# A change to a kernel

A Trainium2 kernel in Tile. Each change is traced through the code before it is run; then its result is given, and at the end why.

## The inputs

From the reference program:

~~~python
D_MODEL = 1024
BATCH = 1
SEQ = 512
DEPTH = 2
GRID_W = 64
CTX_LEN = 256
N_MOD = 9
FFN_HIDDEN = 2816
NORM_EPS = 1e-6
ROPE_THETA = 10000.0
Q_BLOCK = 128
DIFF_HEADS = 4
DIFF_HD = 64
MLA_HEADS = 4
MLA_Q_RANK = 256
MLA_KV_RANK = 128
MLA_NOPE = 128
MLA_ROPE = 64
MLA_V = 128
MLA_SCALE = (MLA_NOPE + MLA_ROPE) ** -0.5
SSD_HEADS = 16
SSD_HD = 64
SSD_INNER = SSD_HEADS * SSD_HD
SSD_GROUPS = 4
SSD_STATE = 128
SSD_CONV = 5
SSD_CHUNK = 128
NA_HEADS = 8
NA_HD = 64
NA_WIN_R = 8
NA_WIN_C = 16
DIFF_W = DIFF_HEADS * 2 * DIFF_HD
MLA_OUT = MLA_HEADS * MLA_V
AB_SIZES = (DIFF_W, DIFF_W, DIFF_W, MLA_Q_RANK, MLA_KV_RANK, MLA_ROPE)
IN_AB = DIFF_W * 3 + MLA_Q_RANK + MLA_KV_RANK + MLA_ROPE
MIX_AB = DIFF_W + MLA_OUT
SSD_CONV_CH = SSD_INNER + 2 * SSD_GROUPS * SSD_STATE
NA_W = NA_HEADS * NA_HD
CD_SIZES = (SSD_INNER, SSD_CONV_CH, 2 * SSD_HEADS, NA_W, NA_W, NA_W)
IN_CD = SSD_INNER + SSD_CONV_CH + 2 * SSD_HEADS + 3 * NA_W
MIX_CD = SSD_INNER + NA_W
~~~

The reference program's inputs, by name, type and shape:

~~~text
x: float32 [1, 512, 1024]
c: float32 [1, 1024]
ctx: float32 [1, 256, 1024]
c_ctx: float32 [1024]
w_mod: float32 [2, 1024, 9216]
b_mod: float32 [2, 9216]
g_ffn1: float32 [2, 1024]
w_ffn1_in: float32 [2, 1024, 5632]
w_ffn1_out: float32 [2, 2816, 1024]
g_mix: float32 [2, 1024]
g_ffn2: float32 [2, 1024]
w_ffn2_in: float32 [2, 1024, 5632]
w_ffn2_out: float32 [2, 2816, 1024]
ab_w_in: float32 [1, 1024, 1984]
ab_lam_q1: float32 [1, 64]
ab_lam_k1: float32 [1, 64]
ab_lam_q2: float32 [1, 64]
ab_lam_k2: float32 [1, 64]
ab_g_subln: float32 [1, 128]
ab_g_q: float32 [1, 256]
ab_w_uq: float32 [1, 256, 768]
ab_g_kv: float32 [1, 128]
ab_w_ukv: float32 [1, 128, 1024]
ab_w_out: float32 [1, 1024, 1024]
cd_w_in: float32 [1, 1024, 4640]
cd_conv_w: float32 [1, 5, 2048]
cd_conv_b: float32 [1, 2048]
cd_dt_bias: float32 [1, 2, 16]
cd_a_log: float32 [1, 2, 16]
cd_d_skip: float32 [1, 2, 16]
cd_g_norm: float32 [1, 1024]
cd_rpb: float32 [1, 8, 15, 31]
cd_w_out: float32 [1, 1536, 1024]
g_final: float32 [1024]
~~~

## The kernel

This version passes the check below. Parts that the changes do not touch are left out, as marked.

~~~python
import math
from contextlib import ExitStack, nullcontext
import numpy as np
import concourse.bass as bass
import concourse.tile as tile
from concourse import mybir
F32 = mybir.dt.float32
F32R = mybir.dt.float32r
BF16 = mybir.dt.bfloat16
AF = mybir.ActivationFunctionType
ALU = mybir.AluOpType
AX = mybir.AxisListType
P = 128
D = 1024
KD = D // P
NX = 512
NC = 256
T = NX + NC
FF = 2816
NFT = FF // P
EPS = 1e-6
GRID_W = 64
SLOT = 774
NU = 39
STREAMS = ((0, 0, NX), (1, NX, NC))
FINE = ((0, 0, 256), (0, 256, 256), (1, NX, NC))
def fine(streams):
    return FINE if len(streams) == 2 else FINE[:2]
class Acc:
    def __init__(self, parts):
        self.parts = parts
    def at(self, m, c0, n):
        for (p0, ap) in self.parts:
            if p0 <= c0 and c0 + n <= p0 + ap.shape[-1]:
                return ap[:m, c0 - p0:c0 - p0 + n]
        raise AssertionError
    def pieces(self, total):
        out = []
        for (p0, ap) in self.parts:
            n = min(ap.shape[-1], total - p0)
            if n > 0:
                out.append((p0, n, ap[:, :n]))
        return out
MLA_SCALE = 192.0 ** -0.5
LAMBDA_INIT = 0.8 - 0.6 * math.exp(0.0)
ROT = [(i + 16) % 32 for i in range(32)]
CONST_COLS = 128 + 256 + 2 + 2
class Hybrid:
    def __init__(self, es, tc, a):
        self.tc, self.nc, self.a = tc, tc.nc, a
        pool = lambda n, b, **k: es.enter_context(tc.tile_pool(name=n, bufs=b, **k))
# ... lines 52 to 65 left out
    def u(self, n=T, dt=F32, name="u"):
        t = self.pu.tile([P, SLOT], dt, tag="u", name=name)
        return t[:, :n]
    def sm(self, n, name, bufs=None, dt=F32):
        k = {} if bufs is None else {"bufs": bufs}
        return self.psm.tile([P, n], dt, tag=f"sm_{name}", name=name, **k)
    def ps(self, name="ps"):
        return self.pps.tile([P, 1024], F32, tag="ps", name=name)
    def pb(self, name="pb"):
        return self.ppb.tile([P, 512], F32, tag="pb", name=name)
    def wraw(self, src):
        n = src.shape[-1]
        r = self.pwr.tile([P, 1024], F32, tag="wr", name="wraw")[:, :n]
        if self.held:
            self.held -= 1
            with self.tc.issue_after(self.gate.ins):
                self.nc.sync.dma_start(r, src)
        else:
            self.nc.sync.dma_start(r, src)
        return r
    def wload(self, src, pool=False):
        nc = self.nc
        n = src.shape[-1]
        r = self.wraw(src)
        H = self.pwh.tile([P, 1024], F32R, tag="wH", name="wH")[:, :n]
        L = self.pwh.tile([P, 1024], F32R, tag="wL", name="wL")[:, :n]
        nc.scalar.copy(H, r)
        (nc.gpsimd if pool else nc.vector).tensor_tensor(L, r, H.bitcast(F32), ALU.subtract)
        return H, L
    def wfeed(self, srcs):
        self.wsrcs.extend(srcs)
    def wahead(self, n):
        while len(self.wq) < n and self.wsrcs:
            self.wq.append(self.wload(self.wsrcs.pop(0)))
    def wtake(self, n):
        self.wahead(n)
        out, self.wq = self.wq[:n], self.wq[n:]
        return out
    def mm3(self, out, l, r, start, stop):
        mm = self.nc.tensor.matmul
        mm(out, l[0], r[0], start=start, stop=False)
        mm(out, l[0], r[1], start=False, stop=False)
        mm(out, l[1], r[0], start=False, stop=stop)
    def acc2(self, name):
        return Acc([(0, self.ps(name))])
    def acc2b(self, name):
        return Acc([(0, self.pb(name)), (NX, self.pb(name))])
    def accs(self, n, name):
        return [self.acc2(name) if i < 2 else self.acc2b(name) for i in range(n)]
    def proj_k(self, blocks, streams, rhs, nk, ready):
        for k in range(nk):
            next(ready)
            for acc, (WH, WL), w0, wk, m in blocks:
                lo = w0 + wk * k
                for (s, c0, n) in streams:
                    self.mm3(acc.at(m, c0, n), (WH[:, lo:lo + m], WL[:, lo:lo + m]),
                             (rhs[0][k][:, c0:c0 + n], rhs[1][k][:, c0:c0 + n]), k == 0, k == nk - 1)
    def proj(self, blocks, streams, rhs, nk, ks=None):
        for (s, c0, n) in streams:
            for k in ks or range(nk):
                for acc, (WH, WL), w0, wk, m in blocks:
                    lo = w0 + wk * k
                    self.mm3(acc.at(m, c0, n), (WH[:, lo:lo + m], WL[:, lo:lo + m]),
                             (rhs[0][k][:, c0:c0 + n], rhs[1][k][:, c0:c0 + n]), k == 0, k == nk - 1)
    def split(self, src, H, L, pool=False):
        nc = self.nc
        nc.scalar.copy(H, src)
        (nc.gpsimd if pool else nc.vector).tensor_tensor(L, src, H.bitcast(F32), ALU.subtract)
    def stacked(self, f, n, key, name):
        nc = self.nc
        S = [self.u(n, F32R, name + "S") for _ in range(2)]
        L = self.u(n, F32R, name + "L")
        for e in range(2):
            r, o = slice(64 * e, 64 * e + 64), slice(64 - 64 * e, 128 - 64 * e)
            nc.scalar.copy(S[e][r], f[r])
            nc.vector.tensor_tensor(L[r], f[r], S[e][r].bitcast(F32), ALU.subtract)
            nc.gpsimd.dma_start(S[e][o], (S[e] if key else L)[r])
        return S, L
    def score2(self, outs, q, k, qs, chunks):
        mm = self.nc.tensor.matmul
        for c0, ks in chunks:
            n = ks.stop - ks.start
            for e, out in outs:
                mm(out[:, c0:c0 + n], q[0][e][:, qs], k[0][e][:, ks], start=True, stop=False)
            for e, out in outs:
                r = slice(64 * e, 64 * e + 64)
                mm(out[:, c0:c0 + n], q[0][e][r, qs], k[1][r, ks], start=False, stop=True)
    def evac_split(self, src, H, L, scale=None):
        nc = self.nc
        if scale is None:
            nc.scalar.copy(H, src)
            nc.vector.tensor_tensor(L, src, H.bitcast(F32), ALU.subtract)
        else:
            nc.scalar.activation(H, src, AF.Identity, scale=scale)
            nc.vector.scalar_tensor_tensor(L, src, scale, H.bitcast(F32), ALU.mult, ALU.subtract)
    def tick(self, n):
        self.due += n
        while self.due >= 1 and self.bg:
            self.due -= 1
            self.bg.pop(0)()
        self.due = min(self.due, 1.0)
    def spawn(self, gen):
        if next(gen, self) is not self:
            self.active.append(gen)
    def step(self):
        stages = list(reversed(self.active))
        for g in stages:
            if next(g, self) is self:
                self.active.remove(g)
            self.fill_some(self.share / len(stages))
    def pipeline(self, items):
        for it in items:
            if callable(it):
                it()
            else:
                if it is not None:
                    self.active.append(it)
                self.step()
        while self.active:
            self.step()
    def fill_until(self, cond):
        while not cond():
            self.credit -= next(self.filler, 0.0)
# ... lines 189 to 201 left out
    def load(self):
        nc, a = self.nc, self.a
        c = self.pc
        self.cst = c.tile([P, CONST_COLS], F32, name="cst")
# ... lines 206 to 210 left out
        self.x = c.tile([P, KD, T], F32, name="x")
        self.bmod = c.tile([P, 2, 9, KD], F32, name="bmod")
        nc.scalar.dma_start(self.bmod, a["bmod"])
        self.gcol = c.tile([P, 7, KD], F32, name="gcol")
        nc.scalar.dma_start(self.gcol, a["gcol"])
        self.neghalf = c.tile([P, 8], F32, name="neghalf")
        nc.gpsimd.memset(self.neghalf, -0.5)
        self.mod = [c.tile([P, 9, KD, 2], F32, name=f"mod{l}") for l in range(2)]
        self.gsc = c.tile([P, 6, KD, 2], F32, name="gsc")
        self.half = c.tile([P, 4, KD, 2], F32, name="half")
    def load_small(self):
        nc, a, c = self.nc, self.a, self.pc
        self.absmall = c.tile([P, 8], F32, name="absmall")
        nc.scalar.dma_start(self.absmall, a["absmall"])
        self.convw = c.tile([P, 16, 6], F32, name="convw")
        nc.scalar.dma_start(self.convw, a["convw"])
        self.rows = c.tile([P, 3, 32], F32, name="rows")
        nc.scalar.dma_start(self.rows, a["cdrows"].unsqueeze(0).to_broadcast((P, 3, 32)))
    def load_x(self):
        for k in range(KD):
            self.nc.sync.dma_start(self.x[:, k], self.a["xT"][:, k])
    def silu_c(self):
        nc, a = self.nc, self.a
        cc = self.sm(KD * 2, "ccol", 1)
        nc.scalar.dma_start(cc, a["ccol"])
        self.sc = self.pc.tile([P, KD, 32], F32, name="sc")
        nc.gpsimd.memset(self.sc, 0.0)
        nc.scalar.activation(self.sc[:, :, 0:2], cc.rearrange("p (k s) -> p k s", s=2), AF.Silu)
    def silu_rows(self):
        nc, a = self.nc, self.a
        self.cb = []
        for s in range(2):
            row = []
            for h in range(2):
                t = self.u(512, name="cb")
                nc.scalar.dma_start(t, a["crow"][s:s + 1, h * 512:(h + 1) * 512].to_broadcast((P, 512)))
                nc.scalar.activation(t, t, AF.Silu)
                row.append(t)
            self.cb.append(row)
    def mod_load(self, dt):
        self.wmod[dt] = []
        for k0, nk in ((0, 3), (3, 3), (6, 2)):
            r = self.u(nk * 256, name="wmod")
            self.gate = self.nc.sync.dma_start(r, self.a["wmodA"][dt][:, k0 * 256:(k0 + nk) * 256])
            self.wmod[dt].append((k0, nk, r))
    def mod_first(self, dt):
        nc = self.nc
        acc = self.pb("modacc")
# ... lines 259 to 271 left out
    def gscale(self, l, which, dt=None):
        sl = slice(0, KD) if dt is None else slice(dt, dt + 1)
        n = sl.stop - sl.start
        gi = which * 2 + l
        ns = 1 if l == 1 and which == 2 else 2
        self.nc.vector.scalar_tensor_tensor(
            self.gsc[:, gi, sl, :ns], self.mod[l][:, 3 * which + 1, sl, :ns], 1.0,
            self.gcol[:, gi, sl].unsqueeze(2).to_broadcast([P, n, ns]), ALU.add, ALU.mult)
    def half_scale(self, l, which):
        i = l * 2 + which
        ns = 1 if l == 1 and which == 1 else 2
        self.nc.vector.tensor_scalar(self.half[:, i, :, :ns], self.mod[l][:, 2 + 6 * which, :, :ns], 0.5, None, ALU.mult)
# ... lines 284 to 287 left out
        acc = self.sm(4, "modp", 4)
# ... lines 289 to 296 left out
    def queue_mods(self, l, js):
        self.silu_rows()
        both = lambda j: l == 0 or j < 5
        for j in js:
            for dt in range(KD):
                self.bg.append(lambda l=l, j=j, dt=dt: self.mod_block(l, j, dt, (0, 1) if both(j) else (0,)))
            if j % 3 == 1:
                self.bg.append(lambda l=l, j=j: self.gscale(l, j // 3))
            elif j in (2, 8):
                self.bg.append(lambda l=l, j=j: self.half_scale(l, j // 6))
# ... lines 307 to 321 left out
    def spread(self, r, n):
        bc = self.pb("bc") if n <= 512 else self.ps("bc")
        for t in range(n // P):
            self.nc.tensor.transpose(bc[:, t * P:(t + 1) * P], r[:, t:t + 1].to_broadcast([P, P]), self.ident)
        return bc[:, :n]
    def norm_begin(self, apart):
        self.acc = self.u(T, name="acc")
        self.sql = self.u(T, name="sql") if apart else None
    def norm_add(self, k, c0, n):
        nc = self.nc
        x, sl = self.x[:, k, c0:c0 + n], slice(c0, c0 + n)
        if k == 0:
            nc.scalar.activation(self.acc[:, sl], x, AF.Square)
        elif k == KD - 1 and self.sql is not None:
            nc.scalar.activation(self.sql[:, sl], x, AF.Square)
        else:
            sq = self.u(n, name="sq")
            nc.scalar.activation(sq, x, AF.Square)
            nc.vector.tensor_tensor(self.acc[:, sl], self.acc[:, sl], sq, ALU.add)
    def norm_next(self, l, which, streams):
        self.nrm = (l, which, fine(streams))
        self.hH = self.hL = None
        self.stats = {}
    def norm_stat(self, ci):
        s, c0, n = self.nrm[2][ci]
        self.stats[ci] = self.rstd((self.acc,) if self.sql is None else (self.acc, self.sql), c0, n, D, EPS)
    def norm_apply(self, ci):
# ... lines 349 to 363 left out
        def scaled(k):
            ts[k] = self.u(n, name="nt")
            nc.vector.scalar_tensor_tensor(ts[k], self.x[:, k, c0:c0 + n], self.gsc[:, gidx, k, s:s + 1], bc, ALU.mult, ALU.mult)
        for k in range(2):
            scaled(k)
        for k in range(KD):
            t, shift = ts.pop(k), self.mod[l][:, shift_j, k, s:s + 1]
            H, L = self.hH[k][:, c0:c0 + n], self.hL[k][:, c0:c0 + n]
# ... lines 372 to 388 left out
    def norm_first(self):
# ... lines 390 to 394 left out
        def scaled(k):
            t = self.u(T, name="nt")
            for (s, c0, n) in STREAMS:
                self.mark = nc.vector.scalar_tensor_tensor(t[:, c0:c0 + n], self.x[:, k, c0:c0 + n], self.gsc[:, 0, k, s:s + 1],
                                                           bc[:, c0:c0 + n], ALU.mult, ALU.mult)
            return t
        def ready():
# ... lines 402 to 405 left out
            for k in range(KD):
# ... lines 407 to 415 left out
                for (s, c0, n) in STREAMS:
                    H = self.hH[k][:, c0:c0 + n]
# ... lines 418 to 421 left out
    def resid(self, acc, d, ch, scal, norm):
        s, c0, n = ch
        xs = self.x[:, d, c0:c0 + n]
        self.nc.vector.scalar_tensor_tensor(xs, acc.at(P, c0, n), scal[:, d, s:s + 1], xs, ALU.mult, ALU.add)
        if norm and n == 256 and d >= KD - 3:
            self.norm_add(d, c0, n)
# ... lines 428 to 459 left out
    def ffn_feed(self, l, which):
        win, wout = self.a[f"win{l}{which}"], self.a[f"wout{l}{which}"]
        f0 = 0
        for nf in (8, 7, 7):
            self.wfeed([win[2 * f0 + j] for j in range(2 * nf)])
            self.wfeed([wout[d][:, f0 * P:(f0 + nf) * P] for d in range(KD)])
            f0 += nf
    def ffn(self, l, which, streams, rate, norm, feed, ready=None):
# ... lines 468 to 471 left out
        for gi, nf in enumerate((8, 7, 7)):
# ... lines 473 to 476 left out
            while i < len(order):
                head = gi == 0 and i == 0
                take = order[i:i + (3 if head else 1)]
                i += len(take)
                if head and ready is not None:
                    next(ready)
                accs = self.accs(len(take), "pgu")
                with self.tc.issue_after(self.mark.ins) if head and ready is not None else nullcontext():
                    blocks = [(acc, w, 0, P, P) for acc, w in zip(accs, self.wtake(len(take)))]
                if not head:
                    self.wahead(1)
                if head and ready is not None:
                    self.proj_k(blocks, streams, (self.hH, self.hL), KD, ready)
                    self.held = 6
# ... lines 491 to 494 left out
                if head:
                    self.wahead(1)
                    if ready is not None:
                        self.queue_mods(0, range(2, 9))
                for acc, (f, half) in zip(accs, take):
                    if half == 0:
                        s = pend[f] = self.u(n, name="sg")
                        for (c0, w, ap) in acc.pieces(n):
                            nc.scalar.activation(s[:, c0:c0 + w], ap, AF.Silu)
                    else:
                        g = pend.pop(f)
                        for (c0, w, ap) in acc.pieces(n):
                            nc.vector.tensor_tensor(g[:, c0:c0 + w], g[:, c0:c0 + w], ap, ALU.mult)
                        H, L = self.u(n, F32R, "gH"), self.u(n, F32R, "gL")
                        self.split(g, H, L, pool=True)
                        gH.append(H)
                        gL.append(L)
                    self.tick(self.rate)
            if gi == 2:
                feed()
            self.out_proj(nf, (gH, gL), streams, self.half[:, 2 * l + which], norm if gi == 2 else None)
            f0 += nf
    def rope(self, acc, dst, scale):
        nc = self.nc
        for (c0, n, ap) in acc.pieces(T):
            nc.scalar.activation(dst[:, c0:c0 + n], ap, AF.Copy, scale=scale)
        rot = self.u(NX, name="rot")
        nc.vector.stream_shuffle(rot, dst[:, :NX], mask=ROT)
        nc.vector.tensor_tensor(rot, rot, self.rsin, ALU.mult)
        nc.vector.tensor_tensor(dst[:, :NX], dst[:, :NX], self.rcos, ALU.mult)
        nc.vector.tensor_tensor(dst[:, :NX], dst[:, :NX], rot, ALU.add)
    def rope_split(self, src, scale, name, put):
        f = self.u(T, name="ropef")
        self.rope(src, f, scale)
        yield
        put(self.stacked(f, T, name == "k", name))
    def softmax_parts(self, ps, cols):
        nc = self.nc
        nm = self.sm(1, "nm")
        nc.vector.tensor_reduce(nm, ps[:, :cols], op=ALU.max, axis=AX.X, negate=True)
        p = self.u(cols, name="p")
        s = self.sm(1, "psum")
        nc.scalar.activation(p, ps[:, :cols], AF.Exp, bias=nm, scale=1.0, accum_out=s)
        r = self.sm(1, "rsum")
        nc.vector.reciprocal(r, s)
        return p, r, s
    def transposes(self, src, n, out):
        for t in range(n):
            self.nc.tensor.transpose(out[:, t * P:(t + 1) * P], src[:, t * P:(t + 1) * P], self.ident)
    def head_values(self, vp, t, out):
        nc = self.nc
        for hd in range(4):
            src = vp[:, hd * P:(hd + 1) * P]
            if (hd + t) % 2:
                nc.vector.tensor_copy(out[hd][:, t], src)
            else:
                nc.scalar.copy(out[hd][:, t], src)
    def key_chunks(self, qt):
        return ((0, NX), (NX, NC)) if qt < 4 else ((NX, NC),)
    def mixer_ab(self):
        nc, a = self.nc, self.a
        h = (self.hH, self.hL)
        rt = self.u(NX, name="rcos")
        nc.sync.dma_start(rt, a["rope"][:, 0])
        self.rcos = rt
        rt = self.u(NX, name="rsin")
        nc.sync.dma_start(rt, a["rope"][:, 1])
        self.rsin = rt
        small = self.absmall
# ... lines 564 to 572 left out
        nlam = self.pc.tile([P, 1], F32, name="nlam")
        nc.vector.scalar_tensor_tensor(nlam, le[:, 1:2], LAMBDA_INIT, le[:, 0:1], ALU.subtract, ALU.subtract)
        def block(i):
            w = self.wtake(1)[0]
            self.wahead(1)
            p = self.acc2("pq")
            self.proj([(p, w, 0, P, P)], STREAMS, h, KD)
            return p
        qk = {}
        def head_block(hd, which, acc=None):
            put = lambda v: qk.__setitem__((hd, which), v)
            acc = block(2 * hd + which) if acc is None else acc
            yield from self.rope_split(acc, 1.0 if which else 0.125, "qk"[which], put)
        cat = [None] * 8
        nc.vector.tensor_scalar(small[:, 4:5], small[:, 0:1], 1.0 - LAMBDA_INIT, None, ALU.mult)
        def to_cat(o, gcol, idx):
            H, L = self.u(T, F32R, "catH"), self.u(T, F32R, "catL")
            for (_, c0, n) in STREAMS:
                pt = self.pb("pt")
                self.transposes(o[:, c0:c0 + n], n // P, pt)
                self.evac_split(pt[:, :n], H[:, c0:c0 + n], L[:, c0:c0 + n], gcol)
            cat[idx] = (H, L)
        def turned(p, n):
            at = self.u(n * P, name="at")
            for t0 in range(0, n, 4):
                m = min(4, n - t0)
                pt = self.pb("pt")
                self.transposes(p[:, t0 * P:], m, pt)
                nc.scalar.copy(at[:, t0 * P:(t0 + m) * P], pt[:, :m * P])
            return at
        def pv(at, kts, v, hd):
            po = self.pb("po")
            for i, kt in enumerate(kts):
                nc.tensor.matmul(po[:, :P], at[:, i * P:(i + 1) * P], v[hd][:, kt],
                                 start=i == 0, stop=i == len(kts) - 1)
            return po[:, :P]
        ods, sss = {}, {}
        def diff(hd, qt):
# ... lines 611 to 615 left out
            kts = range(6) if qt < 4 else range(4, 6)
            n = len(kts)
            off = kts[0] * P
            qs = slice(qt * P, (qt + 1) * P)
# ... lines 620 to 645 left out
        def mla(hd, qt):
# ... lines 647 to 651 left out
            kts = range(6) if qt < 4 else range(4, 6)
            n = len(kts)
            off = kts[0] * P
            qs = slice(qt * P, (qt + 1) * P)
# ... lines 656 to 668 left out
            if qt == 5:
                yield
                to_cat(o, None, 4 + hd)
        half_w = lambda half: lambda d: a["wabo"][d][:, half * 512:(half + 1) * 512]
        half_rhs = lambda half: ([c[0] for c in cat[4 * half:4 * half + 4]], [c[1] for c in cat[4 * half:4 * half + 4]])
        self.wfeed([a["wabqk"][3]] + [a["wabv"][i] for i in range(4)] + [a["wabqk"][i] for i in range(4, 12)]
                   + [a["wuq"][0], a["wukv"], a["wuq"][1]])
        accs = self.accs(3, "pq")
        self.head([(acc, w, 0, P, P) for acc, w in zip(accs, self.wtake(3))])
        items = [head_block(i // 2, i % 2, acc) for i, acc in enumerate(accs)] + [head_block(1, 1)]
        vd = [self.u(T, name="vh").rearrange("p (t e) -> p t e", e=P) for _ in range(4)]
        def values():
# ... lines 681 to 694 left out
            yield
        items.append(values())
        items.append(lambda: self.start_fill(self.ab_fill(h, qk, small, lat)))
        for hd in range(4):
            items.append(lambda s=(2.5, 3.0, 3.0, 4.0)[hd]: self.set_share(s))
            items.append(lambda hd=hd: self.fill_until(lambda: (hd, 1) in qk))
            for qt in range(6):
                items.append(diff(hd, qt))
        items.append(lambda: self.set_share(0.8))
        for hd in range(4):
            items.append(lambda hd=hd: self.fill_until(lambda: len(lat.get("kn", ())) > hd))
            for qt in range(6):
                items.append(mla(hd, qt))
        items.append(lambda: self.fill_some(1000.0))
        self.pipeline(items)
        self.wfeed([half_w(i)(d) for i in range(2) for d in range(KD)])
        self.ffn_feed(0, 1)
        self.out_proj(4, half_rhs(0), STREAMS, self.mod[0][:, 5], None)
        self.out_proj(4, half_rhs(1), STREAMS, self.mod[0][:, 5], (0, 2, STREAMS))
    def start_fill(self, gen):
        self.filler, self.credit = gen, 0.0
    def set_share(self, s):
        self.share = s
    def quanta(self, blocks, streams, rhs, nk, quantum):
        done = 0.0
        for (_, c0, n) in streams:
            for k in range(nk):
                for acc, (WH, WL), w0, wk, m in blocks:
                    lo = w0 + wk * k
                    self.mm3(acc.at(m, c0, n), (WH[:, lo:lo + m], WL[:, lo:lo + m]),
                             (rhs[0][k][:, c0:c0 + n], rhs[1][k][:, c0:c0 + n]), k == 0, k == nk - 1)
                    done += 3 * n / 2400.0
                if done >= quantum:
                    yield done
                    done = 0.0
        if done:
            yield done
    def pieces(self, w, w0, wk, nk, rhs, quantum, evac):
        for (_, c0, n) in STREAMS:
            acc = self.pb("pf")
            done = 0.0
            for k in range(nk):
# ... lines 737 to 739 left out
                done += 3 * n / 2400.0
                if done >= quantum and k < nk - 1:
                    yield done
                    done = 0.0
            evac(c0, n, acc[:, :n])
            yield done
    def rope_x(self, dst):
        nc = self.nc
        rot = self.u(NX, name="rot")
        nc.vector.stream_shuffle(rot, dst[:, :NX], mask=ROT)
        nc.vector.tensor_tensor(rot, rot, self.rsin, ALU.mult)
        nc.vector.tensor_tensor(dst[:, :NX], dst[:, :NX], self.rcos, ALU.mult)
        nc.vector.tensor_tensor(dst[:, :NX], dst[:, :NX], rot, ALU.add)
    def ab_fill(self, h, qk, small, lat):
        nc = self.nc
        def take():
            w = self.wtake(1)[0]
            self.wahead(1)
            return w
        def projected(w, w0, nk, rhs, scale, rope, put, name):
            f = self.u(T, name="pf")
            def evac(c0, n, ap):
                nc.scalar.activation(f[:, c0:c0 + n], ap, AF.Copy, scale=scale)
                if rope and c0 == 0:
                    self.rope_x(f)
            yield from self.pieces(w, w0, P, nk, rhs, 1.2, evac)
            if name is None:
                put(f)
                return
            if name == "kr":
                H, L = self.u(T, F32R, name + "H"), self.u(T, F32R, name + "L")
                self.split(f, H, L)
                put((H, L))
            else:
                put(self.stacked(f, T, name == "k", name))
        for hd in (2, 3):
            for wh in range(2):
                yield from projected(take(), 0, KD, h, 1.0 if wh else 0.125, True,
                                     lambda v, key=(hd, wh): qk.__setitem__(key, v), "qk"[wh])
        raw = []
        for i in range(2):
            yield from projected(take(), 0, KD, h, 1.0, False, raw.append, None)
        def squares(fs):
            acc = self.u(T, name="lacc")
            nc.scalar.activation(acc, fs[0], AF.Square)
            for f in fs[1:]:
                sq = self.u(T, name="lsq")
                nc.scalar.activation(sq, f, AF.Square)
                nc.vector.tensor_tensor(acc, acc, sq, ALU.add)
            return acc
        def scaled(r, fs, gs):
            for (_, c0, n) in STREAMS:
                bc = self.spread(r[:, c0 // P:(c0 + n) // P], n)
                for f, g in zip(fs, gs):
                    nc.vector.scalar_tensor_tensor(f[:, c0:c0 + n], f[:, c0:c0 + n], g, bc, ALU.mult, ALU.mult)
        def parts(fs, key):
            lat[key] = ([], [])
            for f in fs:
                H, L = self.u(T, F32R, "latH"), self.u(T, F32R, "latL")
                self.split(f, H, L)
                lat[key][0].append(H)
                lat[key][1].append(L)
        acc = squares(raw[:2])
        yield from projected(take(), 0, KD, h, 1.0, False, raw.append, None)
        rq = self.rstd((acc,), 0, T, 256, EPS)
        acc = squares(raw[2:])
        kr = projected(take(), 0, KD, h, 1.0, True, lambda v: lat.__setitem__("kr", v), "kr")
        for i in range(2):
            yield next(kr)
# ... lines 809 to 814 left out
        scaled(rk, raw[2:], (small[:, 3:4],))
        yield from kr
        parts(raw[2:], "ckv")
        def evac_to(H, L, scale):
            return lambda c0, n, ap: self.evac_split(ap, H[:, c0:c0 + n], L[:, c0:c0 + n], scale)
        lat.update(qn=[], kn=[], qr=[], v=[self.u(T, name="vh").rearrange("p (t e) -> p t e", e=P) for _ in range(4)])
        wq, wkv, ckv = take(), take(), lat["ckv"]
        for t in range(6):
            vp = self.pb("pvm")
# ... lines 824 to 827 left out
        def query(b):
            H, L = self.u(T, F32R, "qnH"), self.u(T, F32R, "qnL")
            yield from self.pieces(wq, b * 256, P, 2, lat["cq"], 1.2, evac_to(H, L, MLA_SCALE))
            lat["qn"].append((H, L))
        for hd in range(4):
            if hd == 2:
                wq = take()
            yield from query(2 * (hd % 2))
            if hd % 2 == 0:
                yield from projected(wq, 256, 2, lat["cq"], MLA_SCALE, True, lat["qr"].append, "qr")
            H, L = self.u(T, F32R, "knH"), self.u(T, F32R, "knL")
            yield from self.pieces(wkv, hd * P, P, 1, ckv, 1.2, evac_to(H, L, None))
            lat["kn"].append((H, L))
    def mixer_cd(self):
# ... lines 842 to 845 left out
        dsum = self.pc.tile([P, 16], F32, name="dsum")
        nc.vector.tensor_tensor(dsum, rows[:, 2, 0:16], rows[:, 2, 16:32], ALU.add)
        yspill = self.pd.tile([KD, P, NX], F32, name="yspill")
        vspill = self.pd.tile([T, 512], F32, name="vspill")
        csd = self.pd.tile([4, 2, 16, P], F32, name="csd")
# ... lines 851 to 868 left out
        def tcol(t):
            return t * P if t < 4 else 514 + (t - 4) * P
        def tok_transposes(y, name):
            o = self.u(T, name=name)
            for t0, n in ((0, 4), (4, 2)):
                pt = self.pb("ptt")
                for t in range(n):
                    nc.tensor.transpose(pt[:, t * P:(t + 1) * P], y[:, tcol(t0 + t):tcol(t0 + t) + P], self.ident)
                nc.scalar.copy(o[:, t0 * P:(t0 + n) * P], pt[:, :n * P])
            return o
        grp = [{"x": [None, None]} for _ in range(4)]
        def take():
            w = self.wtake(1)[0]
            self.wahead(1)
            return w
        def xbc_done(g, kind, p):
            y = yield from conv(p, {"b": 8 + g, "x0": 2 * g, "x1": 2 * g + 1, "c": 12 + g}[kind], NX if kind == "c" else T, kind)
            if kind == "c":
                grp[g]["cT"] = y
                return
            yield
            o = tok_transposes(y, "tok")
            if kind == "b":
                grp[g]["bT"], grp[g]["b"] = y, o
            else:
                grp[g]["x"][int(kind[1])] = o
        def xbc(g, kind):
            p = self.acc2("pxbc")
            yield from self.quanta([(p, take(), 0, P, P)], STREAMS[:1] if kind == "c" else STREAMS, h, KD, 1.2)
            self.spawn(xbc_done(g, kind, p))
        def xbc_first(kinds):
            accs = self.accs(3, "pxbc")
            self.head([(acc, w, 0, P, P) for acc, w in zip(accs, self.wtake(3))])
            return [xbc_done(0, kind, acc) for kind, acc in zip(kinds, accs)]
        def gate(g):
            pz = self.ps("pz")
            for hf in range(2):
                w = take()
                for kk in range(4):
                    k = hf * 4 + kk
                    for t in range(4):
                        self.mm3(pz[:, t * 256:(t + 1) * 256],
                                 (h[0][k][:, t * P:(t + 1) * P], h[1][k][:, t * P:(t + 1) * P]),
                                 (w[0][:, kk * 256:(kk + 1) * 256], w[1][:, kk * 256:(kk + 1) * 256]),
                                 k == 0 and t % 2 == 0, k == KD - 1 and t % 2 == 1)
                    yield 1.3
            grp[g]["z"] = [self.u(512, name="z") for _ in range(2)]
# ... lines 916 to 922 left out
        tt = self.pc.tile([P, 192], F32, name="dtv")
        dtt = self.pc.tile([P, 192], F32, name="dtt")
        cs = self.pc.tile([P, 2, 6, 16], F32, name="cs")
        ecs = self.pc.tile([P, 2, 6, 16], F32, name="ecs")
        etot = self.pc.tile([P, 2, 6, 16], F32, name="etot")
        wst = self.pc.tile([P, 2, 6, 16], F32, name="wst")
        ldt = self.pc.tile([P, 192], F32, name="ldt")
        ldd = ldt.rearrange("p (t d c) -> p d t c", d=2, c=16)
        dtd = dtt.rearrange("p (t d c) -> p d t c", d=2, c=16)
        def dt_proj():
            p = self.acc2("pdt")
            yield from self.quanta([(p, take(), 0, 32, 32)], STREAMS, h, KD, 1.2)
            self.spawn(steps(p))
        def steps(p):
# ... lines 937 to 962 left out
            ea = self.u(32, name="ea")
            nc.sync.dma_start(ea, a["cdrows"][1:2].to_broadcast((P, 32)))
            nc.scalar.activation(ea, ea, AF.Exp)
            adt = self.u(192, name="adt")
# ... lines 967 to 990 left out
            for dr in range(2):
                nc.vector.tensor_copy(csT[32 * dr:32 * dr + 16], pct[32 * dr:32 * dr + 16, :])
                nc.sync.dma_start(csd[:, dr].rearrange("t h l -> h t l"),
                                  csT[32 * dr:32 * dr + 16].rearrange("h (t l) -> h t l", l=P))
        xcols = [self.x[:, k, NX:T] for k in range(KD)]
# ... lines 996 to 998 left out
        def states(g):
# ... lines 1000 to 1012 left out
            for i in range(5):
                for dr in range(2):
# ... lines 1015 to 1019 left out
                    if i == 0:
                        S = self.u(256, name="S")
                        nc.scalar.copy(S, pst[:, :256])
                    else:
                        S = xcols[4 * dr + ((i - 1) if dr == 0 else (4 - i))]
# ... lines 1025 to 1030 left out
        def chunk(g, t):
# ... lines 1032 to 1038 left out
            E = self.pe.tile([P, 1024], F32, tag="E", name="E")
            E4 = E.rearrange("p (d h l) -> p d h l", d=2, h=4)
            nc.sync.dma_start(E4, csd[t, :, hs(g), :].unsqueeze(0).to_broadcast((P, 2, 4, P)))
            yd = self.u(T, name="yd")
            for b in range(2):
# ... lines 1044 to 1061 left out
                nc.tensor.matmul(po[:, dr * 256:(dr + 1) * 256], cT[:, ts], xcols[4 * dr + t], start=True, stop=True)
            for hh in range(4):
                nc.tensor.matmul(py[:, hh * 64:(hh + 1) * 64], E4[:, 0, hh], xx[hh // 2][:, t, hh % 2],
                                 start=True, stop=True)
            nc.vector.tensor_tensor(yd[:, :512].rearrange("p (d h q) -> p d h q", d=2, h=4),
                                    po.rearrange("p (d h q) -> p d h q", d=2, h=4),
                                    ecs[:, :, t, hs(g)].unsqueeze(3).to_broadcast([P, 2, 4, 64]), ALU.mult)
            y = ytiles[t // 2][:, (t % 2) * 256:(t % 2) * 256 + 256]
            nc.vector.tensor_tensor(yd[:, 512:768], yd[:, 512:768], yd[:, 256:512], ALU.add)
            nc.vector.tensor_tensor(y, py[:, 0:256], yd[:, 0:256], ALU.add)
            nc.vector.tensor_tensor(y, y, yd[:, 512:768], ALU.add)
            nc.vector.tensor_tensor(y, y, grp[g]["z"][t // 2][:, (t % 2) * 256:(t % 2) * 256 + 256], ALU.mult)
            nc.scalar.activation(yd[:, 0:256], y, AF.Square, accum_out=ss[:, t:t + 1])
            if t < 3:
                return
            yield
            v = self.sm(8, "v")[:, :4]
            nc.vector.tensor_scalar(v, ss, 1.0 / 1024, EPS, ALU.mult, ALU.add)
            r = self.sm(8, "r")[:, :4]
            nc.gpsimd.tensor_tensor(r, v, self.neghalf[:, :4], ALU.pow)
            yield
            for i in range(4):
                y = ytiles[i // 2][:, (i % 2) * 256:(i % 2) * 256 + 256]
                nc.vector.scalar_tensor_tensor(y, y, r[:, i:i + 1], gn, ALU.mult, ALU.mult)
            yield
            for b in range(2):
                pt = self.pb("pyt")
                for i in range(4):
                    nc.tensor.transpose(pt[:, i * P:(i + 1) * P],
                                        ytiles[i // 2][:, (i % 2) * 256 + b * P:(i % 2) * 256 + (b + 1) * P], self.ident)
                o = self.u(512, name="yT")
                nc.scalar.copy(o, pt)
                nc.sync.dma_start(yspill[2 * g + b], o)
        vgrid = vspill[0:NX].rearrange("(c r) d -> c r d", r=8)
        nqk, nsp, vpc, orow, oT = {}, {}, {}, {}, [None] * 4
        def na_v(half):
            px = self.ps("pvx")
            pc = self.pb("pvc")
            for hf in range(2):
                w = take()
                for kk in range(4):
                    k = hf * 4 + kk
                    for t in range(6):
                        out = px[:, t * 256:(t + 1) * 256] if t < 4 else pc[:, (t - 4) * 256:(t - 3) * 256]
                        self.mm3(out, (h[0][k][:, t * P:(t + 1) * P], h[1][k][:, t * P:(t + 1) * P]),
                                 (w[0][:, kk * 256:(kk + 1) * 256], w[1][:, kk * 256:(kk + 1) * 256]),
                                 k == 0 and t % 2 == 0, k == KD - 1 and t % 2 == 1)
                    yield 1.92
            cols = slice(half * 256, half * 256 + 256)
            for j in range(3):
                v = self.u(512, name="vn")
                if j % 2:
                    nc.vector.tensor_copy(v, px[:, 512:1024])
                else:
                    nc.scalar.copy(v, pc if j else px[:, 0:512])
                v3 = v.rearrange("p (t d) -> p t d", t=2)
                if j == 2:
                    nc.sync.dma_start(vspill[NX:T, cols].rearrange("(t p) d -> p t d", p=P), v3)
                    continue
                for rr in range(2):
                    nc.sync.dma_start(vgrid[:, 4 * j + rr:4 * j + rr + 3:2, cols], v3[64 * rr:64 * rr + 64])
        def na_load(half):
            for r0, cbs in ((0, (0, 2, 4)), (64, (1, 3, 5)), (384, (6, 8, 9))):
                v = self.u(T, name="vt")
                src = vspill[r0:r0 + 3 * P, half * 256:(half + 1) * 256].rearrange("(t p) d -> p t d", p=P)
                nc.sync.dma_start(v.rearrange("p (t d) -> p t d", t=3), src)
                for i, cb in enumerate(cbs):
                    vpc[(half, cb)] = v[:, i * 256:(i + 1) * 256]
            yield
        def na_proj(i):
            n = T if i % 2 else NX
            acc = self.acc2("pn")
            yield from self.quanta([(acc, take(), 0, P, P)], STREAMS if n > NX else STREAMS[:1], h, KD, 1.2)
            p = acc.parts[0][1]
            f = self.u(n, name="nf")
            to, frm = ("p (c w r) -> p c w r", "p (r c w) -> p c w r") if i % 2 else ("p (c r w) -> p c r w", "p (r c w) -> p c r w")
            nc.scalar.activation(f[:, 0:NX].rearrange(to, c=8, w=8), p[:, 0:NX].rearrange(frm, r=8, w=8), AF.Copy,
                                 scale=1.0 if i % 2 else 0.125)
            if n > NX:
                nc.scalar.copy(f[:, NX:T], p[:, NX:T])
            nqk[i] = f
        def na_split(i):
            nsp[i] = self.stacked(nqk.pop(i), T if i % 2 else NX, i % 2, "n")
            if i % 2:
                hp = i // 2
                nsp[("b", hp)] = [self.u(T, name="rpb") for _ in range(2)]
                for e_ in range(2):
                    nc.sync.dma_start(nsp[("b", hp)][e_], a["rpb"][2 * hp + e_])
            yield
        vkeys = ((0, 2), (1, 3), (3, 5), (4, 6))
        kstart = (0, 64, 192, 256)
        pat = (0, 1, 1, 2)
        def na_unit(hp, gq):
            q, k, bias = nsp[2 * hp], nsp[2 * hp + 1], nsp[("b", hp)]
            sc = self.ps("nsc")
            sc2 = sc.rearrange("p (e k) -> p e k", e=2)
            qs = slice(gq * P, (gq + 1) * P)
            self.score2([(e_, sc2[:, e_]) for e_ in range(2)], q, k, qs, ((0, slice(kstart[gq], kstart[gq] + 256)), (256, slice(NX, T))))
            for e_ in range(2):
                nc.vector.tensor_tensor(sc2[:, e_, 0:256], sc2[:, e_, 0:256], bias[e_][:, pat[gq] * 256:pat[gq] * 256 + 256], ALU.add)
            nm = self.sm(2, "nnm", 4)
            nc.vector.tensor_reduce(nm, sc2, op=ALU.max, axis=AX.X, negate=True)
            s = self.sm(2, "nsum", 4)
            ps = []
            for e_ in range(2):
                p = self.u(512, name="np")
                nc.scalar.activation(p, sc2[:, e_], AF.Exp, bias=nm[:, e_:e_ + 1], scale=1.0, accum_out=s[:, e_:e_ + 1])
                ps.append(p)
            r = self.sm(2, "nrs", 4)
            nc.vector.reciprocal(r, s)
            yield
            ats = []
            for e_ in range(2):
                pt = self.pb("npt")
                self.transposes(ps[e_], 4, pt)
                at = self.u(512, name="nat")
                if e_:
                    nc.vector.tensor_copy(at, pt)
                else:
                    nc.scalar.copy(at, pt)
                ats.append(at)
            yield
            if gq == 0:
                orow[hp] = self.u(512, name="no")
            po = self.pb("npo")
            vk = [vpc[(hp // 2, cb)] for cb in vkeys[gq] + (8, 9)]
            for e_ in range(2):
                nc.tensor.matmul(po[64 * e_:64 * e_ + 64, P:2 * P], r[:, e_:e_ + 1].to_broadcast([P, 64]), self.ident,
                                 start=True, stop=True, tile_position=(0, 64 * e_))
            for i in range(4):
                for e_ in range(2):
                    c0 = (hp % 2) * P + e_ * 64
                    nc.tensor.matmul(po[64 * e_:64 * e_ + 64, :P], vk[i][:, c0:c0 + 64], ats[e_][:, i * P:(i + 1) * P],
                                     start=i == 0, stop=i == 3, tile_position=(0, 64 * e_))
            o = orow[hp]
            nc.scalar.copy(o[:, qs], po[:, P:2 * P])
            nc.vector.tensor_tensor(o[:, qs], po[:, :P], o[:, qs], ALU.mult)
            if gq < 3:
                return
            yield
            H, L = self.u(NX, F32R, "oH"), self.u(NX, F32R, "oL")
            pp = orow[hp].rearrange("p (c r w) -> p r c w", r=8, w=8)
            nat = lambda ap: ap.rearrange("p (r c w) -> p r c w", r=8, w=8)
            nc.scalar.copy(nat(H), pp)
            nc.vector.tensor_tensor(nat(L), pp, nat(H).bitcast(F32), ALU.subtract)
            oT[hp] = (H, L)
        def project_out():
            for half in range(2):
                ys = []
                for b in range(4 * half, 4 * half + 4):
                    f = self.u(NX, name="yld")
                    nc.sync.dma_start(f, yspill[b])
                    H, L = self.u(NX, F32R, "yH"), self.u(NX, F32R, "yL")
                    self.split(f, H, L)
                    ys.append((H, L))
                yield 0.0
                for d in range(KD):
                    acc = Acc([(0, self.pb("po"))])
                    yield from self.quanta([(acc, take(), 0, P, P)], STREAMS[:1], hl(ys), 4, 1.2)
                    self.resid(acc, d, STREAMS[0], self.mod[1][:, 5], False)
        hl = lambda v: ([c[0] for c in v], [c[1] for c in v])
        kinds = ("b", "x0", "x1", "c")
        order = [("dt",), ("c", 0), ("z", 0), ("v", 0)]
        for g in range(1, 4):
            order += [(kind, g) for kind in kinds] + [("z", g)] + ([("v", 1)] if g == 1 else [])
        order += [("n", i) for i in range(8)]
        for o in order:
            kind, g = o[0], o[-1]
            if kind == "dt":
                self.wfeed([a["wdt"]])
            elif kind == "z":
                self.wfeed([a["wz"][g, hf] for hf in range(2)])
            elif kind == "v":
                self.wfeed([a["wnv"][g, hf] for hf in range(2)])
            elif kind == "n":
                self.wfeed([a["wnqk"][g]])
            else:
                self.wfeed([a["wxbc"][{"b": 8 + g, "x0": 2 * g, "x1": 2 * g + 1, "c": 12 + g}[kind]]])
        self.wfeed([a["wcdo1"][d][:, half * 512:(half + 1) * 512] for half in range(2) for d in range(KD)])
        self.wfeed([a["wcdo2"][d] for d in range(KD)])
        self.ffn_feed(1, 1)
        reached, allowed = [], []
        def projections():
            for o in order:
                kind, g = o[0], o[-1]
                while kind == "b" and g not in allowed:
                    yield -1.0
                gen = {"dt": dt_proj, "z": lambda: gate(g), "v": lambda: na_v(g), "n": lambda: na_proj(g)}.get(kind, lambda: xbc(g, kind))
                yield from gen()
                reached.append(o)
            yield from project_out()
        def upto(o):
            return lambda: self.fill_until(lambda: o in reached)
        items = [lambda: self.set_share(6.0)] + xbc_first(("b", "x0", "x1"))
        items.insert(1, lambda: self.start_fill(projections()))
        items += [None] * 5
        budget = (7.7, 5.5, 7.3, 6.0)
        for g in range(4):
            items += [upto(("z", g)), None, None, lambda g=g: self.set_share(budget[g]), states(g), lambda g=g: allowed.append(g + 1)]
            for t in range(4):
                items.append(chunk(g, t))
                if (g, t) == (3, 1):
                    items.append(na_load(0))
                if (g, t) == (3, 2):
                    items += [upto(("n", 1)), na_split(0), na_split(1)]
        items.append(lambda: self.set_share(2.0))
        for hp in range(4):
            for gq in range(4):
                items.append(na_unit(hp, gq))
                if hp < 3 and gq in (1, 2):
                    items += [upto(("n", 2 * hp + 1 + gq)), na_split(2 * hp + 1 + gq)]
                if hp == 1 and gq == 0:
                    items.append(na_load(1))
        items.append(lambda: self.fill_some(1000.0))
        self.pipeline(items)
        self.out_proj(4, hl(oT), STREAMS[:1], self.mod[1][:, 5], (1, 2, STREAMS[:1]))
    def run(self, out):
        a = self.a
        self.out = out
        self.load()
        self.silu_c()
        self.load_x()
        self.load_small()
        for dt in range(3):
            self.mod_load(dt)
        self.norm_begin(True)
        for k in range(KD):
            self.norm_add(k, 0, T)
        ready = self.norm_first()
        self.ffn_feed(0, 0)
        self.ffn(0, 0, STREAMS, 1.0, (0, 1, STREAMS), lambda: self.wfeed([a["wabqk"][i] for i in range(3)]), ready)
        self.mixer_ab()
        self.queue_mods(1, range(0, 5))
        self.ffn(0, 1, STREAMS, 0.7, (1, 0, STREAMS), lambda: self.ffn_feed(1, 0))
        self.queue_mods(1, range(5, 9))
        self.ffn(1, 0, STREAMS, 0.6, (1, 1, STREAMS), lambda: self.wfeed([a["wxbc"][i] for i in (8, 0, 1)]))
        self.mixer_cd()
        self.ffn(1, 1, STREAMS[:1], 0, (None, None, STREAMS[:1]), lambda: None)
        self.norm_apply(1)
def _consts():
    c = np.zeros((P, CONST_COLS), np.float32)
    c[:, 0:128] = np.eye(P)
    i = np.arange(P)
    c[:, 128:256] = i[:, None] <= i[None, :]
    c[:, 256:384] = i[:, None] >= i[None, :]
    for g in range(4):
        for s in range(2):
            c[32 * g + s, 384 + s] = 1.0
    c[:, 386:388] = 1.0
    return c
def _rope():
    t = np.arange(NX)
    row = (t // GRID_W).astype(np.float32)
    col = (t % GRID_W).astype(np.float32)
    nf = 16
    freqs = (np.float32(10000.0) ** (-np.arange(nf, dtype=np.float32) / np.float32(nf))).astype(np.float32)
    ar, ac = row[:, None] * freqs, col[:, None] * freqs
    ang = np.concatenate([ar, ar, ac, ac], axis=-1).astype(np.float32)
    cos, sin = np.cos(ang), np.sin(ang)
    sign = np.where((np.arange(64) % 32) < 16, -1.0, 1.0).astype(np.float32)
    tab = np.stack([cos.T, (sin * sign).T], axis=1)
    return np.ascontiguousarray(np.concatenate([tab, tab], axis=0).astype(np.float32))
# ... lines 1324 to 1340 left out
def _layout(i):
    f = lambda v: np.ascontiguousarray(v)
    i = {k: np.asarray(v) for k, v in i.items()}
    o = {}
    xa = np.concatenate([i["x"][0], i["ctx"][0]], 0)
# ... lines 1346 to 1397 left out
def hybrid_kernel(tc, args, out):
    with ExitStack() as es:
        Hybrid(es, tc, args).run(out)
def kernel(**inputs):
    import concourse.bacc as _bacc
    from concourse.bass_utils import run_bass_kernel_spmd as _run
    arrays = _layout(inputs)
    nc = _bacc.Bacc("TRN2", target_bir_lowering=False, num_devices=1)
    args, feed = {}, {}
    for name, v in arrays.items():
        feed[f"in_{name}"] = v
        args[name] = nc.dram_tensor(f"in_{name}", v.shape, mybir.dt.from_np(v.dtype), kind="ExternalInput").ap()
    out = nc.dram_tensor("out_y", (P, KD, NX), F32, kind="ExternalOutput").ap()
# ... lines 1411 to 1416 left out
~~~

## The check

Each version is built for the chip and then run in the instruction-level simulator with its race detector on. The run must end, and the outputs must be finite and agree with the reference within bounds. A version can fail by a data race, a semaphore race, a deadlock, NaN or inf, wrong values, a read of memory that it has not written, or a refusal by the build. The simulator fills memory that was never written with NaN and refuses most reads of bytes that still belong to an earlier tile. Tile gives a tile its slot at its first write; tiles of one tag take their slots in the order in which the code first writes them, while other ready work may be reordered; a deadlock over slots is found when the kernel is built.

## Change 1, to the kernel above

~~~diff
--- before.py
+++ after.py
@@ -1206,18 +1206,22 @@
             nc.vector.tensor_tensor(nat(L), pp, nat(H).bitcast(F32), ALU.subtract)
             oT[hp] = (H, L)
         def project_out():
+            ys = [None] * 8
+            def fetch(b):
+                f = self.u(NX, name="yld")
+                nc.sync.dma_start(f, yspill[b])
+                H, L = self.u(NX, F32R, "yH"), self.u(NX, F32R, "yL")
+                self.split(f, H, L)
+                ys[b] = (H, L)
+            for b in range(4):
+                fetch(b)
+            yield 0.0
             for half in range(2):
-                ys = []
-                for b in range(4 * half, 4 * half + 4):
-                    f = self.u(NX, name="yld")
-                    nc.sync.dma_start(f, yspill[b])
-                    H, L = self.u(NX, F32R, "yH"), self.u(NX, F32R, "yL")
-                    self.split(f, H, L)
-                    ys.append((H, L))
-                yield 0.0
                 for d in range(KD):
+                    if not half and d >= 1:
+                        fetch(4 + d - 1) if d < 1 + 4 else None
                     acc = Acc([(0, self.pb("po"))])
-                    yield from self.quanta([(acc, take(), 0, P, P)], STREAMS[:1], hl(ys), 4, 1.2)
+                    yield from self.quanta([(acc, take(), 0, P, P)], STREAMS[:1], hl(ys[4 * half:4 * half + 4]), 4, 1.2)
                     self.resid(acc, d, STREAMS[0], self.mod[1][:, 5], False)
         hl = lambda v: ([c[0] for c in v], [c[1] for c in v])
         kinds = ("b", "x0", "x1", "c")
@@ -1264,7 +1268,7 @@
                     items.append(na_load(0))
                 if (g, t) == (3, 2):
                     items += [upto(("n", 1)), na_split(0), na_split(1)]
-        items.append(lambda: self.set_share(2.0))
+        items.append(lambda: self.set_share(2.3))
         for hp in range(4):
             for gq in range(4):
                 items.append(na_unit(hp, gq))
~~~

### Trace

1. The hunks, in order.
 - `project_out`: `ys` becomes an eight-entry list. A helper `fetch(b)` writes a `yld`, a `yH` and a `yL` tile, all of tag `u`, after a DMA from DRAM tile `yspill[b]`. Blocks 0 to 3 are fetched before the loops. Blocks 4 to 7 are fetched at d = 1, 2, 3, 4 of half 0. The `yield 0.0` of half 1 is gone.
 - The `quanta` call takes `hl(ys[4 * half:4 * half + 4])`. PSUM tag `pb`, the weight tags and `resid` are otherwise unchanged.
 - `set_share(2.0)` becomes `set_share(2.3)`, so the filler is traced faster between attention stages.

2. Indices and names. At half 0, d = 1 gives `fetch(4)`, d = 2 `fetch(5)`, d = 3 `fetch(6)`, d = 4 `fetch(7)`, and d = 5, 6, 7 give None. d = 0 fetches nothing. Half 0 slices `ys[0:4]`, all filled before its first use. Half 1 slices `ys[4:8]`, filled by d = 4 of half 0. `hl` is defined after `project_out` but before the generator runs. No index fails.

3. Weights. `take()` is still called once per d, in the order of `wcdo1`, half outer and d inner. Each block has width 512, which is four k blocks of 128. The feed matches.

4. Operands. `split` is the default form: a ScalarE copy from SBUF to an F32R tile, then a VectorE subtract over SBUF tiles starting at partition 0. The DMA comes from the SP queue with no cast. These are legal and the same kind as before.

5. Does `fetch(6)` read `yspill[6]` after it is written? The writer is `nc.sync.dma_start(yspill[2 * g + b], o)` in `chunk(3, 3)`, after three printed yields following the `if t < 3` test's predecessors. Costs are needed. A q projection is 8 * 3 * 512 / 2400 = 5.12, a k projection 7.68, so n0 to n7 cost 51.2. One d of `project_out` costs 2.56. `fetch(4)` and `fetch(5)` belong to g = 2 and were written a group earlier.

6. A correction to step 5's count: printed in `chunk` are the yields after the `t < 3` return, after the `pow`, and after the scaling, so three; more may lie in the omitted lines. On the assumption that `fill_some` simply adds its argument and spends it, group 3's work is 38.6 and four chunks at 7.3 pay 29.2. `upto(("z", 3))` therefore leaves a debt near 10. Two None steps at 7.3 and eight more steps at 6.0 (states, four chunks, `na_load`, two splits) bring the account to about 52.6. `project_out` thus begins near the step that enters `chunk(3, 3)`.

7. `fetch(6)` is reached at 51.2 + 7.68 = 58.9. With 2.3 per step the account is 54.9, 57.2, 59.5, so it is traced about three steps after `chunk(3, 3)` enters, close to the step that writes `yspill[6]`. Before the change it was reached at 51.2 + 20.5 = 71.7, far behind the write. This ordering lies in omitted lines (`fill_some`, the middle of `chunk`), so it stays open as a possible read of an unwritten DRAM region.

8. How many `u` slots are alive while both halves are held? `NU = 39`; the pool's creation is left out, and the constant is taken as its count. Half 0 tiles are read by every d up to 7, so from `fetch(7)` to the end of half 0 there are 8 pairs, 16 tiles. Before, only 8 were held.

9. The attention side at the same time, taken at `na_split(3)`, where the account is about 64 and half 0 ends at 71.7.
 - `nqk` 4 to 7 have been produced, because `project_out` follows `("n", 7)`, and are not yet split: 4.
 - Head pair 0: q stack 3, k stack 3, two `rpb` tiles: 8. Its unit gq = 3 is still to be traced.
 - Head pair 1 after its splits: 8.
 - `vt` for half 0: 3.
 - `orow[0]`: 1.
 - `ys`: 16.
 The sum is 40, before two `np` and two `nat` tiles of units in flight. The old code has 32 here, and 36 with those four: within 39.

10. Can reordering relieve it? The scores and bias add of head pair 0's last unit write PSUM only, so PE and VectorE work might run ahead and free its 8 tiles. That is limited: `ps` tiles rotate in order, and the softmax of that unit writes `np` tiles that stand later in tag `u`.
 The 8 half 0 tiles cannot be freed early in the same way. The later d blocks need `pb` tiles, which are first written in code order behind `npt` transposes, and those read `np` tiles that need a `u` slot.

11. A later point, if half 0 were to last past `na_load(1)` until `oT[0]` and `orow[1]` are written: head pair 1 holds 8, `vt` 6, `nqk` 4, `oT[0]` 2, `orow[1]` 1, `ys` 16, `np` and `nat` 4. The sum is 41 with head pair 0 gone altogether. The old code has 33. Earlier release of some of head pair 1's tiles is barred, since its units gq = 2 and 3 come later and need `ps` tiles in order. Here reordering offers little: the next `u` tile waits for a release, the release waits for a `pb` or `ps` tile, and that waits for a `u` tile.

12. Does the faster share avoid it? It shortens the attention steps spanned by half 0 from about ten to about nine. It also brings `fetch` forward. Starting some steps later does not help: with head pairs 1 and 2 both held, 8 + 8 + 2 `nqk` + 6 `vt` + 2 `oT` + 1 `orow` + 16 is 43.

13. Races. The DMA out of `yspill` and the slot reuse are tracked by tile accesses, and PSUM use is unchanged. Semaphores are all generated. Nothing new arises there.

14. Weighing. The open DRAM order of step 7 would show only in a run. The slot shortage of steps 9 to 11 would be met first, as the build finds it: eight additional `u` tiles held across attention stages, against a budget of 39 that the old code nearly fills. The omitted pacing lines decide the exact overlap, so the finding is likely, not certain. The forecast is a deadlock over slots of tag `u`.

Verdict before the run: it deadlocks (chance of passing: 32 in 100).

### Result

The version produced NaN or inf.

~~~text
NonfiniteError: yspill_18491 has 65536 nan elements, 100%
~~~

## Trying a fix

Step 7 found this as an open possibility: the 65536 NaN elements of `yspill_18491` are one 128 by 512 block, likely block 6, fetched before `chunk(3, 3)` is traced to its store. A repair must let each late `fetch` follow its own store in code order.

~~~diff
--- before.py
+++ after.py
@@ -1093,4 +1093,6 @@
                 nc.scalar.copy(o, pt)
                 nc.sync.dma_start(yspill[2 * g + b], o)
+                spilled.append(2 * g + b)
+        spilled = []
         vgrid = vspill[0:NX].rearrange("(c r) d -> c r d", r=8)
         nqk, nsp, vpc, orow, oT = {}, {}, {}, {}, [None] * 4
@@ -1217,8 +1219,11 @@
                 fetch(b)
             yield 0.0
+            late = list(range(4, 8))
             for half in range(2):
+                while half and late:
+                    fetch(late.pop(0))
                 for d in range(KD):
-                    if not half and d >= 1:
-                        fetch(4 + d - 1) if d < 1 + 4 else None
+                    if d and late and late[0] in spilled:
+                        fetch(late.pop(0))
                     acc = Acc([(0, self.pb("po"))])
                     yield from self.quanta([(acc, take(), 0, P, P)], STREAMS[:1], hl(ys[4 * half:4 * half + 4]), 4, 1.2)
~~~

Inside half 0 a block is fetched only once its store stands in the code. Any remainder is fetched at the start of half 1, the place where the passing version fetched all four, though share 2.3 leaves somewhat fewer steps before it. No fetch comes earlier than in the failing version, which was built without a slot deadlock, so `u` holds no more tiles at any point. The left-out pacing and a possible value fault behind the NaN remain as risks. Chance of passing: 86 in 100.

The patched version passed the check.

The run confirms that letting late fetches follow their stores removes the NaN and that the kernel builds at share 2.3; it was not run on a chip. This cures the fault at the price of some prefetch lead. "`u` holds no more tiles at any point" is too strong: a delayed `yld` can briefly add one. That the block was number 6 rests on left-out pacing; the message shows only one whole block of NaN. The loop `while half and late` has no `spilled` test, and neither do the fetches of blocks 0 to 3. Except for blocks 0 and 1, their order still rests on pacing, which held in this build but may not hold after a change to it.

## Why change 1 failed

Tile derives dependencies in the order in which the code traces accesses. A read traced before its writer has nothing to wait for; the later write waits for the read instead. Before the change only pacing put these reads behind their writes. On a chip the load would bring whatever DRAM held into the output projection. The rule comes from Tile's tracking; the chip case is not run.

The trace in hindsight. Step 7 rightly called this "a possible read of an unwritten DRAM region", but left it open. The printed code already showed that no condition in `project_out` names block 6, while the write sits behind three printed yields. `step` also takes stages from `reversed(self.active)` and fills after each, so the filler can reach `fetch(6)` before an old chunk's last segment.

Step 13 then said "Nothing new arises there", on the ground that accesses are tracked. Tracking orders a read only behind writes traced before it, so that step passes over what step 7 had left open.

Steps 9 to 12 add up as written (40, 41 and 43), but take a count of tiles live in trace order for a likely slot cycle, with pacing assumed. The failing version was built and ran into NaN, so its deadlock did not occur. The patched version also builds at share 2.3, and its code still allows fetches during half 0. Step 14 ranked this disproved shortage above the unguarded read.

To carry over. When a load of a spilled DRAM block is moved earlier in a generator that is paced against its producer, find the code condition that makes the write come first in trace order; if only pacing does, count the steps. The order then holds for that pacing alone, and a change to the pacing or to the place of the read calls for a new count or a condition in the code.
